# A change to a kernel

A Trainium2 kernel in raw Bass. Each change is traced through the code before it is run; then its result is given, and at the end why.

## The inputs

From the reference program:

~~~python
D_MODEL = 1024
BATCH = 1
SEQ = 512
DEPTH = 1
D_MIX = D_MODEL
D_A = D_MIX // 2
D_B = D_MIX - D_A
HEAD_DIM = 64
N_GROUPS_A = D_A // HEAD_DIM
N_GROUPS_B = D_B // HEAD_DIM
K_SHORT = 3
K_CONFORMER = 31
K_FFN = 3
D_FF = 2816
D_IN = 3 * D_A + 2 * D_B
RMS_EPS = 1e-6
LN_EPS = 1e-5
DEPTH_2 = 2
CHUNK = 64
N_MIXERS = 2
RET_HEADS = 4
RET_DK = D_MODEL // RET_HEADS
RET_DV = 2 * RET_DK
RET_QK = RET_HEADS * RET_DK
RET_VW = RET_HEADS * RET_DV
ROPE_BASE = 10000.0
ATT_HEADS = 16
ATT_DH = D_MODEL // ATT_HEADS
PAST_CHUNKS = 8
BAND_PAST = PAST_CHUNKS * CHUNK
BAND = (PAST_CHUNKS + 1) * CHUNK
MAX_REL = 256
REL_TABLE = MAX_REL + CHUNK
D_FF_2 = 4 * D_MODEL
EPS = 1e-6
_drawn_inputs = setup_inputs
def setup_inputs(seed=0):
    out = dict(first_inputs(seed))
    for name, value in second_inputs(seed + 1).items():
        if name != "x":
            out[name + "_2"] = value
    return out
def setup_inputs(seed=0):
    import zlib
    import numpy as np
    out = dict(_drawn_inputs(seed))
    spreads = {}
    factors = {'ln_b_b': 4.739,
     'ret_gn_g_2': 13.802,
     'att_rel_bias_2': 64.0,
     'mlp_norm_g_2': 4.615,
     'att_w_in_2': 3.485,
     'att_w_out_2': 3.43}
    for name, (base, spread) in spreads.items():
        noise = np.random.default_rng([zlib.crc32(name.encode()), seed]).standard_normal(out[name].shape)
        drawn = base * np.exp(spread * noise) if base else spread * noise
        out[name] = __import__('jax').numpy.asarray(drawn.astype(out[name].dtype))
    for name, factor in factors.items():
        out[name] = (out[name] * factor).astype(out[name].dtype)
    return out
~~~

## The kernel

This version passes the check below. Parts that the changes do not touch are left out, as marked.

~~~python
from contextlib import ExitStack
import concourse.bass as bass
from concourse import mybir
import numpy as np
F32 = mybir.dt.float32
F32R = mybir.dt.float32r
ALU = mybir.AluOpType
ACT = mybir.ActivationFunctionType
P = 128
SEQ = 512
D = 1024
KT = D // P
ST = SEQ // P
HALF = 128
FF = 2816
D_A = 512
# ... lines 17 to 41 left out
MIX_IN_BLOCKS = MIX_UNITS // 2
PARTS_BEHIND = {11: (2, 1, 3), 12: (2, 3, 5), 13: (3, 1, 3), 14: (3, 3, 5)}
# ... lines 44 to 56 stand in the diff
PACKED = 1280
TURNED = ((4, 0, 512), (5, 512, 512), (6, 1024, 256))
# ... lines 59 to 62 left out
BLOCK_KINDS = {"mix": ["raw"] * 14, "ffn": (["raw"] * 8 + list(QUARTERS)) * 2 + ["raw"] * 10, "ret": ["raw"] * 32, "att": ["raw"] * 16,
               "mlp0": (["raw"] * 4 + list(QUARTERS)) * MLP_CHUNKS, "mlp1": (["raw"] * 4 + list(QUARTERS)) * MLP_CHUNKS}
ADDED_TO = {"b11": (0, 0), "b21": (0, 0), "t1": (1, 1), "b22": (0, 1), "t2": (0, 1), "t3": (1, 1), "t4": (1, 0)}
# ... lines 66 to 81 left out
        self.block, self.unit = Count(), Count()
        self.latest = None
    def made(self, sem, k=1):
        self.of[sem].n += k
        self.latest = sem
        return k
    def next(self, sem, k=1):
        self.of[sem].n += k
        return self.of[sem].value()
    def now(self, sem):
        return self.of[sem].value()
# ... lines 93 to 96 left out
        before = [x.n for x in every]
# ... lines 98 to 108 left out
def build(nc, phases, x_in, w_in, w_out, w_gate, w_up, w_down, ret_w_in, ret_w_out, att_w_in,
          att_w_out, w1, w2, rel_bias, params, consts, out):
    ident_c, cos_c, sin_c, decay_c = consts
    x_tiles = x_in.rearrange("(k p) s -> p k s", p=P)
    ctx = ExitStack()
    with ctx:
        def sb(name, shape, dt=F32):
            return ctx.enter_context(nc.sbuf_tensor(name, shape, dt))
# ... lines 117 to 121 left out
        raw = sb("raw", [P, 2, 2048])
        wh = sb("w_hi", [P, 2, 2048], F32R)
# ... lines 124 to 133 left out
        av = sb("att_v", [P, ST, 512], F32R)
        pth = sb("probs_t_hi", [P, PACKED], F32R)
        ptl = sb("probs_t_lo", [P, PACKED], F32R)
        r_bc = sb("r_bc", [P, SEQ])
# ... lines 138 to 140 left out
        ones = sb("ones", [P, P])
# ... lines 142 to 148 left out
        ps = ctx.enter_context(nc.psum_tensor("ps", [P, 8, SEQ], F32))
        bias_dram = nc.dram_tensor("bias_by_query", (ATT_HEADS, P, SEQ), F32).ap()
        bias_rows = nc.dram_tensor("bias_rows", (ATT_HEADS, EXT), F32).ap()
        diag = diag_rows[:, :].rearrange("p (i c) -> p i c", i=ST)
# ... lines 153 to 169 left out
        def first_square(k):
            return ps[:, SQUARE_BANK[k], :] if k in SQUARE_BANK else x_squares[:, k, :]
# ... lines 172 to 186 left out
        def operand(kind, k):
            if kind in ("b21", "t4"):
                cut = slice(0, 256) if kind == "b21" else slice(256, 512)
                return hh[:, k, cut], hl[:, k, cut]
            if kind in ("t1", "t2"):
                cut = slice(0, 256) if kind == "t1" else slice(256, 512)
# ... lines 193 to 195 left out
        def halves_of(block, half):
            return block.rearrange("p (k c) -> p k c", c=256)[:, :, HALF * half:HALF * (half + 1)]
# ... lines 198 to 209 left out
        def sem(name):
            sems.append(ctx.enter_context(nc.semaphore(name)))
            return sems[-1]
        w_landed = [sem(f"w_landed{i}") for i in range(2)]
# ... lines 214 to 229 left out
        w_hi = sem("w_hi")
        w_lo = sem("w_lo")
        unit_done = sem("unit_done")
# ... lines 233 to 236 left out
        hi_made = sem("hi_made")
        curve_made = sem("curve_made")
        to_hi = sem("to_hi")
        to_curve = sem("to_curve")
        stats_in = sem("stats_in")
# ... lines 242 to 250 left out
        dve_step = sem("dve_step")
        x_landed = [sem(f"x_landed{i}") for i in range(X_LOADS)]
# ... lines 253 to 257 left out
        bias_spread = sem("bias_spread")
        tab_landed = sem("tab_landed")
# ... lines 260 to 270 stand in the diff
        short_step = sem("short_step")
        long_scaled = sem("long_scaled")
# ... lines 273 to 285 left out
        block = ctx.enter_context(nc.Block())
# ... lines 287 to 308 left out
        def _(sp):
            c = Counts(sp, sems)
            def load(matrix, k0, nk, c0, width):
                slot = c.block.n % 2
                if c.block.turn is not None:
                    sp.wait_ge(w_lo, 2 * c.block.value(-1) + (lows[2 * raw_blocks[c.block.n - 2] + 2] - 2 * (c.block.n - 1)))
                elif c.block.n > 1:
                    sp.wait_ge(w_lo, lows[2 * raw_blocks[c.block.n - 2] + 2])
                dst = raw[:, slot, 0:nk * width].rearrange("p (k c) -> p k c", k=nk)
                rows = slice(k0, k0 + nk) if isinstance(k0, int) else bass.ds(k0, nk)
                wide = slice(c0, c0 + width) if isinstance(c0, int) else bass.ds(c0, width)
                src = matrix.rearrange("(k p) f -> p k f", p=P)[:, rows, wide]
                sp.dma_start(dst, src).then_inc(w_landed[slot], c.made(w_landed[slot], 16))
                c.block.n += 1
            def load_quarter(matrix, i, q, turn, rows, cols):
                src = matrix.rearrange("(k p) f -> p k f", p=P)
                sp.dma_start(down(turn)[q].rearrange("p (k c) -> p k c", k=4),
                             src[:, i * 8 + rows:i * 8 + 8:2, 512 * cols:512 * (cols + 1)]).then_inc(down_landed[q], 16)
            def outs_k4(matrix, k0):
                for b in range(2):
                    load(matrix, k0, 4, 512 * b, 512)
            def outs_k8(matrix, k0, nk=KT):
                for b in range(4):
# ... lines 332 to 348 stand in the diff
                            load(w_in, 0, KT, c0 + 256 * j, 256)
                    outs_k4(w_out, 0)
                    outs_k4(w_out, 4)
                if f == "ffn":
                    def gate_and_up(i, b):
                        load(w_gate, 0, KT, i * 1024 + 256 * b, 256)
                        load(w_up, 0, KT, i * 1024 + 256 * b, 256)
                    for i in range(2):
# ... lines 357 to 360 left out
                        if i == 0:
                            sp.wait_ge(unit_done, 2 * begins(f))
# ... lines 363 to 366 left out
                        sp.wait_ge(w_lo, lows[2 * (here + 6) + 2])
                        load_quarter(w_down, i, 2, i, 1, 1)
                        sp.wait_ge(w_lo, lows[2 * (here + 7) + 2])
                        load_quarter(w_down, i, 1, i, 0, 1)
                        if i == 0:
                            sp.wait_ge(w_lo, lows[2 * (here + 8 + QUARTERS.index("t1")) + 2])
                            sp.wait_ge(t1_copied, i + 1)
# ... lines 374 to 413 left out
                if f in ("mlp0", "mlp1"):
                    m = int(f[-1])
                    def load_quarters(i):
                        turn = first_turn(f) + i
                        here = begins(f) + 11 * (i - 1)
                        if i == 0:
                            sp.wait_ge(unit_done, 2 * begins(f))
                        else:
                            sp.wait_ge(w_lo, lows[2 * (here + 4 + QUARTERS.index("t1")) + 2])
                            sp.wait_ge(t1_copied, turn)
                        load_quarter(w2[m], i, 0, turn, 0, 0)
                        if i:
                            sp.wait_ge(t2_made, 4 * turn)
                        load_quarter(w2[m], i, 3, turn, 1, 0)
                        if i:
                            sp.wait_ge(t3_made, 2 * turn)
                            sp.wait_ge(w_lo, lows[2 * (here + 4 + QUARTERS.index("t3")) + 2])
                        load_quarter(w2[m], i, 1, turn, 0, 1)
                        load_quarter(w2[m], i, 2, turn, 1, 1)
                    for i in range(MLP_CHUNKS):
                        for b in range(4):
                            if i and b == 2:
                                load_quarters(i)
                            load(w1[m], 0, KT, i * 1024 + 256 * b, 256)
# ... lines 438 to 449 stand in the diff
            c = Counts(pool, sems)
            nc.gpsimd.memset(ones[:, :], 1.0).then_inc(ones_set, 1)
            def low_half(slot, half, signal=w_lo, tiles=slice(None)):
                cut = (slice(None), slot, tiles, slice(HALF * half, HALF * (half + 1)))
                view = [t[:, :, :].rearrange("p s (k c) -> p s k c", c=256)[cut] for t in (wl, raw, wh)]
                nc.gpsimd.tensor_tensor(view[0], view[1], view[2].bitcast(F32), ALU.subtract).then_inc(signal, c.made(signal))
            def next_half(slot, half):
                pool.wait_ge(w_hi, c.next(w_hi))
# ... lines 458 to 466 left out
            def short_filter(t):
# ... lines 468 to 474 left out
                pool.wait_ge(short_step, c.now(short_step))
                nc.gpsimd.tensor_tensor(y, y, r_bc[:, :], ALU.mult).then_inc(short_ready, c.made(short_ready))
# ... lines 477 to 484 stand in the diff
                next_half(u // 2 % 2, u % 2)
                if u in PARTS_BEHIND:
# ... lines 487 to 489 left out
            for b in range(MIX_IN_BLOCKS, n_blocks):
                kind, turn = plan[b], turn_of(b)
                for half in range(2):
# ... lines 493 to 495 left out
                    pool.wait_ge(w_hi, 2 * b + half + 1)
                    source = raw[:, raw_blocks.index(b) % 2, :] if kind == "raw" else down(turn)[HOME[kind]]
                    nc.gpsimd.tensor_tensor(halves_of(wl[:, b % 2, :], half), halves_of(source, half),
                                            halves_of(wh[:, b % 2, :], half).bitcast(F32), ALU.subtract).then_inc(
                        w_lo, c.made(w_lo))
                if kind == "b11":
                    pool.wait_ge(w_lo, lows[2 * b + 2])
                    pool.wait_ge(down_landed[1], 16 * (turn + 1))
                    for cut in (slice(0, 1024), slice(1024, 2048)):
                        nc.gpsimd.tensor_tensor(down(turn)[0][:, cut], down(turn)[1][:, cut], down(turn)[0][:, cut], ALU.subtract).then_inc(t1_made, 1)
                if kind == "b22":
# ... lines 507 to 512 stand in the diff
            banks = [4]
            def product(o, a, b, first, last):
                nc.tensor.matmul(o, a[0], b[0], start=first, stop=False, skip_group_check=True)
                nc.tensor.matmul(o, a[0], b[1], start=False, stop=False, skip_group_check=True)
                return nc.tensor.matmul(o, a[1], b[0], start=False, stop=last, skip_group_check=True)
# ... lines 518 to 589 left out
            def spread(parts=1, signal=stats_done, bank=5):
                for i in range(ST):
                    if parts and i % (ST // parts) == 0:
                        pe.wait_ge(stats_in, c.next(stats_in))
                    mm = nc.tensor.matmul(ps[:, bank, P * i:P * (i + 1)], ones[:, :], diag[:, i, :],
                                          start=True, stop=True, skip_group_check=True)
                mm.then_inc(signal, c.made(signal))
# ... lines 597 to 652 left out
            def quarter(kind, turn, half, banks_of):
# ... lines 654 to 662 left out
                ready = {"b11": a11_ready, "b21": a12_ready, "t4": a12_ready}.get(kind, s_ready)
                for m in range(2):
                    for k in range(4):
                        if half == 0 and m == 0:
                            pe.wait_ge(ready, 4 * turn + k + 1)
# ... lines 668 to 672 left out
            def seven_products(turn):
                n = c.unit.n
                banks_of = {"a": (n % 4, (n + 1) % 4), "c": ((n + 2) % 4, (n + 3) % 4)}
                for kind in QUARTERS:
                    for half in range(2):
# ... lines 678 to 687 stand in the diff
                        unit8(X)
                        for g in taps_after(u):
# ... lines 690 to 692 left out
                            for m in range(2):
                                mm = nc.tensor.matmul(ps[:, 6 + m, :], tap_w[:, g % 4, m, :], upad[:, 2 + m, g:g + SEQ],
                                                      start=g == 0, stop=g == TENSOR_TAPS - 1, skip_group_check=True)
# ... lines 696 to 699 left out
                    for t in range(4):
                        mm = nc.tensor.matmul(ps[:, 5, :], ones[:, :], cacc[:, t, :], start=t == 0, stop=t == 3,
                                              skip_group_check=True)
# ... lines 703 to 785 left out
                if f == "att":
# ... lines 787 to 792 left out
                    def scores(h):
                        if h % 2 == 0:
                            pe.wait_ge(qk_ready, c.next(qk_ready, 2))
                            pe.wait_ge(k_copied[h % 4 // 2], 64 * (h // 4 + 1))
                        t = h % 4 // 2
                        q = (qh, ql)[h % 2][:, t, :]
                        k_hi, k_lo = (ko[:, t, :], ko[:, 2 + t, :]) if h % 2 else (kh[:, t, :], kl[:, t, :])
                        for i in SCORES:
                            bank, at = SCORES[i]
                            n = P * (i + 1)
                            if i == 0 and h:
                                pe.wait_ge(s_taken, ST * h)
                            if i == 1 and h >= 2:
                                pe.wait_ge(pt_ready, pt_before_att + len(TURNED) * (h - 1))
                            nc.tensor.matmul(ps[:, bank, at:at + n], q[:, P * i:P * (i + 1)], k_hi[:, 0:n],
                                             start=True, stop=False, skip_group_check=True)
                            mm = nc.tensor.matmul(ps[:, bank, at:at + n], q[:, P * i:P * (i + 1)], k_lo[:, 0:n],
                                                  start=False, stop=True, skip_group_check=True)
                            if i != 0:
                                mm.then_inc(scores_done, c.made(scores_done))
# ... lines 813 to 844 left out
                    scores(0)
                    unit_v(X)
                    v_units = c.unit.n
                    scores(1)
                    turn(0)
                    for h in range(1, ATT_HEADS):
# ... lines 851 to 858 stand in the diff
                        if s == 1 and h > 1:
                            unit_v(X)
                            v_units = c.unit.n
                        if last_group and s == 1:
                            scores(h + 1)
# ... lines 864 to 880 left out
                    unit4(H, 4, fresh=0, last=(mix_ready, ATT_HEADS))
                    for _ in range(3):
# ... lines 883 to 899 stand in the diff
            def convert(n=1):
                for _ in range(n):
                    place = c.of[w_hi]
                    halves = place.n
                    if place.turn is None and halves >= 2 * n_blocks:
                        return
                    slot, half = halves // 2 % 2, halves % 2
                    kind = "raw" if place.turn is not None else plan[halves // 2]
                    if kind == "raw":
                        r = raw_blocks.index(halves // 2) if place.turn is None else None
                        at = place.value(-(halves % 4)) * 4 + 16 if r is None else 16 * (r // 2 + 1)
                        act.wait_ge(w_landed[slot if r is None else r % 2], at)
                        source = halves_of(raw[:, slot if r is None else r % 2, :], half)
                    else:
                        turn = turn_of(halves // 2)
                        source = psum_half(half) if kind in ("t2", "t4") else halves_of(down(turn)[HOME[kind]], half)
                    if kind in ("b11", "b21", "b22"):
                        act.wait_ge(down_landed[{"b11": 0, "b21": 3, "b22": 2}[kind]], 16 * (turn + 1))
                    if kind == "t1":
                        act.wait_ge(t1_made, 2 * (turn + 1))
                    if kind == "t3":
                        act.wait_ge(t3_made, 2 * (turn + 1))
                    if kind in ("t2", "t4"):
                        act.wait_ge(t2_made, 4 * turn + (2 if kind == "t2" else 4))
                        if half:
                            act.wait_ge(t_lo, 4 * turn + (1 if kind == "t2" else 3))
                    nc.scalar.activation(halves_of(wh[:, slot, :], half), source, ACT.Copy).then_inc(w_hi, c.made(w_hi))
# ... lines 927 to 939 left out
            def prep(d, place, kind, name, row, bank=None):
# ... lines 941 to 943 left out
                signal = last_square if last else curve_made
# ... lines 945 to 980 left out
            def seven_products(turn, prepare=None, beside=None):
                for u in range(14):
# ... lines 983 to 991 left out
                    if prepare and u >= 10:
# ... lines 993 to 995 left out
                        if prepare[0] == "final":
                            act.wait_ge(*c.own())
                            for n in (2 * (u - 10), 2 * (u - 10) + 1):
                                d = LAST_TILES[n]
                                nc.scalar.activation(x[:, d, :], x[:, d, :], ACT.Copy, scale=prow("final_norm_g_2", d)).then_inc(
# ... lines 1001 to 1003 left out
            def value_hi(dst, c0):
# ... lines 1005 to 1010 left out
                last.then_inc(hi_made, c.made(hi_made))
            def spread_bias(n):
                q = P // BIAS_PIECES
                skewed = bass.AP(bias_rows.tensor, P - 1 - q * n, [[EXT, ATT_HEADS], [-1, q], [1, SEQ]])
                act.dma_start(bias_dram[:, q * n:q * (n + 1), :], skewed).then_inc(bias_spread, 16)
            def load_bias(h):
                for p0, n in ((0, 448), (64, SEQ)):
                    act.dma_start(bias[p0:p0 + 64, h % 4, 0:n], bias_dram[h, p0:p0 + 64, 0:n]).then_inc(bias_landed[h % 4], 16)
# ... lines 1019 to 1046 stand in the diff
                nxt = next_prep(f)
                if f == "mix":
                    make_roots()
                    for u in range(MIX_UNITS):
                        after_unit()
                        for g in taps_after(u + 1):
                            for m in range(2):
                                last = nc.scalar.activation(tap_w[:, g % 4, m, :], ident[:, :], ACT.Copy,
# ... lines 1055 to 1139 left out
                if f == "ret":
                    def head(h, prepare=None):
# ... lines 1142 to 1147 left out
                        def v_unit(n):
                            act.wait_ge(unit_done, c.next(unit_done))
                            for s in (2 * n - 4, 2 * n - 3) if n >= 2 else ():
                                last = nc.scalar.activation(hh[:, 4 + s, :], ps[:, s, :], ACT.Copy, scale=rc[:, s:s + 1])
                            if n >= 2:
                                last.then_inc(hi_made, c.made(hi_made))
                            c.unit.n += 1
                            if n % 2:
                                convert(2)
                        for n in range(3):
                            v_unit(n)
                        for j in range(ST):
                            act.wait_ge(to_hi, c.next(to_hi))
                            cut = slice(BY_KEY[j], BY_KEY[j] + SEQ - P * j)
# ... lines 1162 to 1227 left out
                if f == "att":
# ... lines 1229 to 1252 left out
                    def v_unit(n):
                        act.wait_ge(unit_done, c.next(unit_done))
                        for m in range(2):
                            s = 2 * n + m
                            each = ps[:, c.unit.n % banks[0], 256 * m:256 * (m + 1)].rearrange("p (h d) -> p h d", h=4)
                            last = nc.scalar.activation(av_part(s, 0), each, ACT.Copy, scale=rc[:, s:s + 1])
                        last.then_inc(hi_made, c.made(hi_made))
                        c.unit.n += 1
                        if n:
                            convert(2)
                    def exps(h):
                        act.wait_ge(to_curve, c.next(to_curve))
                        for i in range(ST):
                            cut = slice(BY_QUERY[i], BY_QUERY[i] + P * (i + 1))
                            last = nc.scalar.activation(probs[:, h % 2, cut], probs[:, h % 2, cut], ACT.Exp,
                                                        bias=nmx[:, i:i + 1], accum_out=rs[:, i:i + 1])
                        last.then_inc(curve_made, c.made(curve_made))
                        if h + 4 < ATT_HEADS:
                            load_bias(h + 4)
# ... lines 1272 to 1275 left out
                    def mixed_copy(h):
# ... lines 1277 to 1279 left out
                        nc.scalar.activation(mixed[h % 2][64:P, :], ps[64:P, 7, :], ACT.Copy).then_inc(mix_copied, 1)
                    def mixed_hi(h):
                        rows = slice(64 * (h % 2), 64 * (h % 2) + 64)
                        act.wait_ge(mix_added, h + 1)
                        nc.scalar.activation(hh[rows, h // 2, :], mixed[h % 2][rows, :], ACT.Copy).then_inc(hi_made, c.made(hi_made))
# ... lines 1285 to 1296 left out
                    v_unit(0)
                    copy_k_lo(1)
                    exps(0)
                    v_unit(1)
                    exps(1)
                    probs_hi()
                    for h in range(1, ATT_HEADS):
# ... lines 1304 to 1312 stand in the diff
                        if s == 1 and h > 1:
                            v_unit(1)
                        if last_group and s == 1:
                            exps(h + 1)
                            after_unit()
                            mixed_copy(h - 1)
                        else:
# ... lines 1320 to 1324 left out
                            if h + 1 < ATT_HEADS:
                                exps(h + 1)
# ... lines 1327 to 1329 left out
                    mixed_copy(ATT_HEADS - 1)
                    mixed_hi(ATT_HEADS - 1)
# ... lines 1332 to 1342 stand in the diff
            V = nc.vector
            banks = [4]
            def bank():
                return ps[:, c.unit.n % banks[0], :]
            def refine(signal=dve_step):
                dve.wait_ge(curve_made, c.next(curve_made))
# ... lines 1349 to 1356 left out
                V.tensor_tensor(rc, rc, t4, ALU.mult).then_inc(signal, c.made(signal))
                dve.wait_ge(signal, c.now(signal))
            def mean_square(n, eps):
                V.tensor_scalar(ms, ps[:, 4, 0:ST], 1.0 / n, eps, ALU.mult, ALU.add).then_inc(to_curve, c.made(to_curve))
            def diagonals(col, spread=True, parts=1):
                if parts > 1:
# ... lines 1363 to 1368 stand in the diff
                V.tensor_tensor(diag, each, of, ALU.mult).then_inc(stats_in, c.made(stats_in))
                if spread:
                    dve.wait_ge(stats_done, c.next(stats_done))
            def factor_rows():
# ... lines 1373 to 1375 left out
                dve.wait_ge(curve_made, c.next(curve_made))
# ... lines 1377 to 1384 left out
                V.tensor_tensor(r_bc[:, :], rough, t, ALU.mult).then_inc(dve_step, c.made(dve_step))
# ... lines 1386 to 1391 left out
            def factor():
                spread_factor()
                V.tensor_copy(r_bc[:, :], ps[:, 5, :]).then_inc(dve_step, c.made(dve_step))
                dve.wait_ge(dve_step, c.now(dve_step))
            def input_lo(d, name, row):
                dve.wait_ge(hi_made, c.next(hi_made))
                V.scalar_tensor_tensor(xl[:, d, :], x[:, d, :], prow(name, row + d), xh[:, d, :].bitcast(F32),
                                       ALU.mult, ALU.subtract).then_inc(x_ready, c.made(x_ready))
            def start_sums(prepare):
                if prepare[0] == "double":
                    V.memset(r_bc[:, :], 0.0).then_inc(dve_step, c.made(dve_step))
                V.memset(ssq[:, :], 0.0).then_inc(dve_step, c.made(dve_step))
            def sum_squares(place, prepare, last, four=False):
                def add_squares(total, which, signal):
                    dve.wait_ge(curve_made, c.next(curve_made))
                    dve.wait_ge(*c.own())
                    square = ps[:, 4 + place % 4, :] if four else square_bank(place, which)
                    V.tensor_tensor(total[:, :], total[:, :], square, ALU.add).then_inc(
                        signal, c.made(signal))
                if prepare[0] == "double":
                    add_squares(ssq, 0, dve_step)
                    add_squares(r_bc, 1, stats_in if last else dve_step)
                else:
                    add_squares(ssq, 0, stats_in if last else dve_step)
# ... lines 1416 to 1418 left out
            def finish_tile(order, n, prepare, four=False):
                final = prepare[0] == "final"
# ... lines 1421 to 1430 stand in the diff
                else:
                    next_lo(order[n - 1], prepare)
                    next_lo(order[n], prepare)
                    sum_squares(n - 1, prepare, False, four)
                    sum_squares(n, prepare, True, four)
# ... lines 1436 to 1442 left out
            def out_units4(prepare=None, between=None):
                for n, d in enumerate(K4_ORDER):
# ... lines 1445 to 1447 left out
                    signal = unit_taken if m else x_added if prepare else dve_step
                    V.tensor_tensor(x[:, d, :], x[:, d, :], ps[:, 2 * half + m, :], ALU.add).then_inc(signal, c.made(signal))
# ... lines 1450 to 1492 left out
            def seven_products(turn, prepare=None, masks=False):
                n0 = c.unit.n
                block = n0 // 2
                for u in range(14):
                    kind, half = QUARTERS[u // 2], u % 2
                    where = (n0 + half + (0 if kind in IN_A else 2)) % 4
                    cols, rows = ADDED_TO[kind]
# ... lines 1500 to 1512 left out
                    if u == 5:
# ... lines 1514 to 1516 left out
                        if masks:
                            dve.wait_ge(w_lo, lows[2 * (block + 1) + 2])
# ... lines 1519 to 1533 left out
            def hid_lo(k, src):
                dve.wait_ge(hi_made, c.next(hi_made))
                V.tensor_tensor(hl[:, k, :], src, hh[:, k, :].bitcast(F32), ALU.subtract).then_inc(hid_ready, c.made(hid_ready))
            dve.wait_ge(p_landed, 16)
            for d in range(KT):
                dve.wait_ge(x_landed[d * X_LOADS // KT], 16)
                input_lo(d, "norm_mix_g", 0)
                for k in ADDS_AFTER.get(d, ()):
# ... lines 1542 to 1548 stand in the diff
            V.tensor_copy(ext[:, 0:255], ext[:, 255:256].to_broadcast([ATT_HEADS, 255])).then_inc(dve_step, c.made(dve_step))
            V.memset(ext[:, 575:640], 0.0).then_inc(ext_built, c.made(ext_built))
# ... lines 1551 to 1555 left out
            for f in phases:
                nxt = next_prep(f)
                if f == "mix":
                    factor_rows()
                    conv_at = list(FIRST_TAP)
                    def conv(pair, taps):
                        for _ in range(taps):
                            for t in (2 * pair, 2 * pair + 1):
# ... lines 1564 to 1581 left out
                                signal = conv_done if last and t < 2 else dve_step
# ... lines 1583 to 1593 left out
                    for j in range(2):
# ... lines 1595 to 1602 left out
                        for t in range(2):
                            dve.wait_ge(curve_made, c.next(curve_made))
                            u = upad[:, 2 * j + t, PADC:PADC + SEQ]
                            signal = u_ready if (j, t) == (1, 1) else dve_step
# ... lines 1607 to 1635 left out
                    def layer_norm(n):
                        if n == 0:
# ... lines 1638 to 1644 left out
                            for t in (2, 3):
                                dve.wait_ge(dve_step, c.now(dve_step))
                                dve.wait_ge(curve_made, c.next(curve_made))
                                signal = stats_in if t == 3 else dve_step
# ... lines 1649 to 1712 left out
                if f == "ret":
# ... lines 1714 to 1819 left out
                    def v_unit(n):
                        dve.wait_ge(unit_done, c.next(unit_done))
                        dve.wait_ge(hi_made, c.next(hi_made))
                        for s in (2 * n - 4, 2 * n - 3):
                            i = V.scalar_tensor_tensor(hl[:, 4 + s, :], ps[:, s, :], rc[:, s:s + 1], hh[:, 4 + s, :].bitcast(F32),
                                                       ALU.mult, ALU.subtract)
                            if s % 2:
                                i.then_inc(unit_taken, c.made(unit_taken, 3 if n == 2 else 1))
                            else:
                                i.then_inc(dve_step, c.made(dve_step))
                        c.unit.n += 1
# ... lines 1831 to 1860 left out
                if f == "att":
                    banks[0] = 2
                    factor()
                    def value_lo():
                        dve.wait_ge(unit_done, c.next(unit_done))
                        dve.wait_ge(hi_made, c.next(hi_made))
                        half = c.unit.n % 2
                        for m in range(2):
                            s = 2 * half + m
                            signal = unit_taken if m else dve_step
                            each = bank()[:, 256 * m:256 * (m + 1)].rearrange("p (h d) -> p h d", h=4)
                            V.scalar_tensor_tensor(av_part(s, 1), each, rc[:, s:s + 1], av_part(s, 0).bitcast(F32),
                                                   ALU.mult, ALU.subtract).then_inc(signal, c.made(signal))
                        c.unit.n += 1
                    def qk_taken(n):
                        scaled(hval[:, n % 2, :], scale=0.125 if n % 2 == 0 else 1.0)
                    def qk_lo(n, later=0):
# ... lines 1878 to 1884 left out
                        for rows, lo, hi in pairs:
                            signal = qk_ready if rows is high else dve_step
# ... lines 1887 to 1899 left out
                    def normalise(h):
                        dve.wait_ge(curve_made, c.next(curve_made))
                        V.reciprocal(rinv, rs).then_inc(dve_step, c.made(dve_step))
                        dve.wait_ge(dve_step, c.now(dve_step))
                        for i in range(ST):
                            cut = slice(BY_QUERY[i], BY_QUERY[i] + P * (i + 1))
                            signal = p_ready if i == ST - 1 else dve_step
                            V.tensor_scalar(probs[:, h % 2, cut], probs[:, h % 2, cut], rinv[:, i:i + 1], None, ALU.mult).then_inc(signal, c.made(signal))
                    def probs_lo():
                        for bk, at, n in TURNED:
                            dve.wait_ge(hi_made, c.next(hi_made))
                            cut = slice(at, at + n)
                            V.tensor_tensor(ptl[:, cut], ps[:, bk, 0:n], pth[:, cut].bitcast(F32), ALU.subtract).then_inc(pt_ready, c.made(pt_ready))
                    def mixed_add(h):
                        rows = slice(64 * (h % 2), 64 * (h % 2) + 64)
                        dve.wait_ge(mix_copied, h + 1)
                        V.tensor_tensor(mixed[h % 2][rows, :], ps[0:64, 7, :], mixed[h % 2][64:P, :], ALU.add).then_inc(mix_added, 1)
                    def mixed_lo(h):
                        rows = slice(64 * (h % 2), 64 * (h % 2) + 64)
# ... lines 1919 to 1922 left out
                    def out_narrow(n):
                        dve.wait_ge(unit_done, c.next(unit_done))
                        for m in range(2):
                            d = K4_ORDER[2 * n + m]
                            signal = unit_taken if m else dve_step
                            V.tensor_tensor(x[:, d, :], x[:, d, :], ps[:, m, :], ALU.add).then_inc(signal, c.made(signal))
# ... lines 1929 to 1945 left out
                    value_lo()
                    normalise(1)
                    probs_lo()
                    for h in range(1, ATT_HEADS):
                        s, last_group = h % 4, h >= ATT_HEADS - 4
                        if s == 0:
# ... lines 1952 to 1960 stand in the diff
                        if s == 1 and h > 1:
                            value_lo()
                        if last_group and s == 1:
# ... lines 1964 to 1966 left out
                            normalise(h + 1)
# ... lines 1968 to 1974 left out
                        else:
# ... lines 1976 to 1982 left out
                            normalise(h + 1)
# ... lines 1984 to 1987 left out
                    mixed_lo(ATT_HEADS - 1)
                    banks[0] = 4
# ... lines 1990 to 2001 stand in the diff
def constants():
    half = D // RET_HEADS // 2
# ... lines 2004 to 2037 left out
~~~

## The check

Each version is built for the chip and then run in the instruction-level simulator with its race detector on. The run must end, and the outputs must be finite and agree with the reference within bounds. A version can fail by a data race, a semaphore race, a deadlock, NaN or inf, wrong values, a read of memory that it has not written, or a refusal by the build. The simulator fills memory that was never written with NaN and refuses most reads of bytes that still belong to an earlier tile. The race detector takes semaphore waits and drains, with what follows from them, as order. Queue order serves between TensorE's matmuls and transposes, except in the row-tile case below; on another engine it does not order a compute instruction's write after an earlier compute instruction's read, whatever the distance. It also counts as data races, when nothing orders them, two engines on one PSUM bank and 32-partition quadrant, reads included; two matmuls from different row tiles of one tiling mode into one bank and quadrant; and two Pool instructions in which different Q7 cores both read or both write the same 16 partitions, the cores being counted from each operand's start partition. A wait on an engine's compute instruction covers its earlier compute instructions. Most reads of SBUF or PSUM bytes last written under another tensor's name are refused, padding included.

## Change 1, to the kernel above

~~~diff
--- before.py
+++ after.py
@@ -44,13 +44,14 @@
 SHORT_BEHIND = {16: 0, 17: 1, 18: 2, 19: 3}
 LONG_BEHIND = {8: 2, 9: 3}
 APAD_BEHIND = {13: 0, 14: 1, 15: 2, 16: 3}
+SQUARES_AFTER = {1: (0,), 3: (1, 2), 5: (3, 4), 7: (5, 6, 7)}
 ADDS_AFTER = {7: (1, 2, 3, 4, 5, 6, 7)}
-SQUARE_BANK = {k: 4 + (k - 1) % 4 for k in range(1, KT)}
+SQUARE_BANK = {1: 4, 2: 2, 3: 3, 4: 5, 5: 6, 6: 7, 7: 4}
 CONV_BANK = [5, 4, 5, 4]
 X_LOADS = 4
-WARM_FIRST = 14
-X_BY_SP = (2, 3)
-OUT_PIECES = ((0, 0, KT), (1, 0, KT), (2, 0, KT), (3, 0, KT // 2), (3, KT // 2, KT))
+WARM_FIRST = 9
+OUT_BY_POOL = (7,)
+OUT_BY_SP = (0, 1, 2, 3, 4, 5, 6)
 SUMMED = KT - 2
 BY_KEY = [0, 640, 1024, 512]
 BY_QUERY = [0, 1024, 128, 512]
@@ -260,11 +261,11 @@
         out_ready = sem("out_ready")
         out_stored = sem("out_stored")
         ones_set = sem("ones_set")
+        r_copied = sem("r_copied")
         r_spread = sem("r_spread")
         last_square = sem("last_square")
+        pool_ready = sem("pool_ready")
         u_ready = sem("u_ready")
-        first_landed = sem("first_landed")
-        first_hi = sem("first_hi")
         first_lo = sem("first_lo")
         squares_read = sem("squares_read")
         part_made = sem("part_made")
@@ -332,17 +333,11 @@
                     load(matrix, k0, nk, 256 * b, 256)
             for f in phases:
                 if f == "mix":
-                    first = raw[:, 0, :].rearrange("p (k c) -> p k c", k=KT)
-                    block = w_in.rearrange("(k p) f -> p k f", p=P)[:, :, 3 * D_A:3 * D_A + 256]
-                    sp.dma_start(first[:, 0:4, :], block[:, 0:4, :]).then_inc(first_landed, 16)
-                    sp.dma_start(first[:, 4:8, :], block[:, 4:8, :]).then_inc(w_landed[0], c.made(w_landed[0], 16))
-                    c.block.n += 1
-                    n = KT // X_LOADS
-                    for i in X_BY_SP:
-                        sp.dma_start(x[:, n * i:n * (i + 1), :], x_tiles[:, n * i:n * (i + 1), :]).then_inc(x_landed[i], 16)
                     for j in range(2):
-                        if j:
-                            load(w_in, 0, KT, 3 * D_A + 256 * j, 256)
+                        load(w_in, 0, KT, 3 * D_A + 256 * j, 256)
+                        if j == 0:
+                            n = KT // X_LOADS
+                            sp.dma_start(x[:, 0:n, :], x_tiles[:, 0:n, :]).then_inc(x_landed[0], 16)
                         load(w_in, 0, KT, 4 * D_A + 256 * j, 256)
                     for c0 in (0, 2 * D_A, D_A):
                         for j in range(2):
@@ -438,12 +433,9 @@
                         if i == 0:
                             load_quarters(0)
             assert c.block.n == len(raw_blocks)
-            out_tiles = out.rearrange("(k p) s -> p k s", p=P)
-            for ready, (i, first, _) in enumerate(OUT_PIECES):
-                if first == 0:
-                    sp.wait_ge(out_ready, ready + 1)
-                    cut = (slice(None), slice(0, KT // 2), slice(P * i, P * (i + 1)))
-                    sp.dma_start(out_tiles[cut], x[cut]).then_inc(out_stored, 16)
+            for ready, n in enumerate(OUT_BY_SP):
+                sp.wait_ge(out_ready, ready + 1)
+                sp.dma_start(out[P * n:P * (n + 1), :], x[:, n, :]).then_inc(out_stored, 16)
             sp.wait_ge(out_stored, 16 * KT)
         @block.gpsimd
         def _(pool):
@@ -477,8 +469,6 @@
             for signal, tiles in ((first_lo, slice(0, KT // 2)), (w_lo, slice(KT // 2, KT))):
                 for half in range(2):
                     if signal is first_lo:
-                        pool.wait_ge(first_hi, half + 1)
-                    else:
                         pool.wait_ge(w_hi, c.next(w_hi))
                     low_half(0, half, signal, tiles)
             for u in range(2, MIX_UNITS):
@@ -507,6 +497,9 @@
                     pool.wait_ge(t1_made, 2 * (turn + 1))
                     for cut in (slice(0, 1024), slice(1024, 2048)):
                         nc.gpsimd.tensor_tensor(down(turn)[1][:, cut], down(turn)[2][:, cut], down(turn)[1][:, cut], ALU.subtract).then_inc(t3_made, 1)
+            pool.wait_ge(r_copied, 1)
+            for n in OUT_BY_POOL:
+                nc.gpsimd.tensor_tensor(x[:, n, :], x[:, n, :], r_bc[:, :], ALU.mult).then_inc(pool_ready, 1)
         @block.tensor
         def _(pe):
             c = Counts(pe, sems)
@@ -678,10 +671,12 @@
                         quarter(kind, turn, half, banks_of)
             order = NATURAL
             pe.wait_ge(ones_set, 1)
+            pe.wait_ge(w_landed[0], 16)
             keep_warm(WARM_FIRST)
             for f in phases:
                 if f == "mix":
                     unit_pair(X, order=order, ready=x_ready, fresh=True, early=first_lo)
+                    pe.wait_ge(squares_read, 2)
                     unit8(X, between=sums)
                     unit8(X)
                     for u in range(4, MIX_UNITS):
@@ -851,8 +846,8 @@
                         s, last_group = h % 4, h >= ATT_HEADS - 4
                         if s == 0:
                             qk_unit(3)
+                            scores(h + 1)
                             unit_v(X)
-                            scores(h + 1)
                             mix(h - 1)
                             turn(h)
                             continue
@@ -883,17 +878,15 @@
                         unit4(H, 4)
                     order = K4_ORDER
             last_stats()
-            for i in range(ST):
-                pe.wait_ge(stats_in, c.next(stats_in))
-                nc.tensor.matmul(ps[:, 4 + i, 0:P], ones[:, :], diag[:, i, :], start=True, stop=True,
-                                 skip_group_check=True).then_inc(r_spread, 1)
+            spread(ST, r_spread)
+            spread(0, r_spread, 6)
         @block.scalar
         def _(act):
             c = Counts(act, sems)
             act.dma_start(prm[:, :], params).then_inc(p_landed, 16)
             for i in range(X_LOADS):
                 n = KT // X_LOADS
-                if i not in X_BY_SP:
+                if i:
                     act.dma_start(x[:, n * i:n * (i + 1), :], x_tiles[:, n * i:n * (i + 1), :]).then_inc(x_landed[i], 16)
             act.dma_start(ident[:, :], ident_c).then_inc(c_landed, 16)
             act.dma_start(ext[:, 255:575], rel_bias).then_inc(ext_landed, 16)
@@ -1019,28 +1012,18 @@
             act.wait_ge(ones_set, 1)
             nc.scalar.activation(cols[:, 0:1], ones[:, 0:1], ACT.Copy).then_inc(act_step, c.made(act_step))
             banks = [4]
-            def first_rows(rows, half, signal):
-                cut = (slice(None), slice(4 * rows, 4 * rows + 4), slice(None))
-                nc.scalar.activation(halves_of(wh[:, 0, :], half)[cut], halves_of(raw[:, 0, :], half)[cut], ACT.Copy).then_inc(
-                    signal, c.made(signal))
-            act.wait_ge(first_landed, 16)
-            first_rows(0, 0, first_hi)
+            convert(2)
             act.wait_ge(p_landed, 16)
             for d in range(KT):
-                if d == 2:
-                    first_rows(0, 1, first_hi)
-                if d == 4:
-                    act.wait_ge(w_landed[0], 16)
-                    first_rows(1, 0, w_hi)
-                    first_rows(1, 1, w_hi)
                 act.wait_ge(x_landed[d * X_LOADS // KT], 16)
                 nc.scalar.activation(xh[:, d, :], x[:, d, :], ACT.Copy, scale=prow("norm_mix_g", d)).then_inc(
                     hi_made, c.made(hi_made))
-            convert(2)
-            for k in range(KT):
-                if k >= 5:
-                    act.wait_ge(squares_read, k - 4)
-                nc.scalar.activation(first_square(k), x[:, k, :], ACT.Square).then_inc(curve_made, c.made(curve_made))
+                if d == KT - 1:
+                    convert(2)
+                for k in SQUARES_AFTER.get(d, ()):
+                    if k == KT - 1:
+                        act.wait_ge(squares_read, 1)
+                    nc.scalar.activation(first_square(k), x[:, k, :], ACT.Square).then_inc(curve_made, c.made(curve_made))
             act.wait_ge(ext_built, 1)
             act.dma_start(bias_rows, ext[:, :]).then_inc(ext_stored, 16)
             for f in phases:
@@ -1304,9 +1287,9 @@
                         s, last_group = h % 4, h >= ATT_HEADS - 4
                         if s == 0:
                             qk_unit(3)
+                            exps(h + 1)
+                            v_unit(0)
                             mixed_copy(h - 1)
-                            v_unit(0)
-                            exps(h + 1)
                             probs_hi()
                             mixed_hi(h - 1)
                             continue
@@ -1332,11 +1315,12 @@
                     banks[0] = 4
                     out_units4(nxt)
             make_root()
-            for ready, (i, _, end) in enumerate(OUT_PIECES):
-                if end == KT:
-                    act.wait_ge(out_ready, ready + 1)
-                    cut = (slice(None), slice(KT // 2, KT), slice(P * i, P * (i + 1)))
-                    act.dma_start(out.rearrange("(k p) s -> p k s", p=P)[cut], x[cut]).then_inc(out_stored, 16)
+            act.wait_ge(hi_made, c.now(hi_made))
+            act.wait_ge(r_spread, 2)
+            nc.scalar.activation(r_bc[:, :], ps[:, 6, :], ACT.Copy).then_inc(r_copied, 1)
+            for done, n in enumerate(OUT_BY_POOL):
+                act.wait_ge(pool_ready, done + 1)
+                act.dma_start(out[P * n:P * (n + 1), :], x[:, n, :]).then_inc(out_stored, 16)
         @block.vector
         def _(dve):
             c = Counts(dve, sems)
@@ -1363,6 +1347,7 @@
                     for i in range(ST):
                         V.tensor_scalar(diag[:, i, :], ident[:, :], col[:, i:i + 1], None, ALU.mult).then_inc(
                             stats_in, c.made(stats_in))
+                    dve.wait_ge(r_spread, 1)
                     return
                 each = bass.AP(ident[:, :].tensor, ident[:, :].offset, [ident[:, :].ap[0], [0, ST], [1, P]])
                 of = bass.AP(col.tensor, col.offset, [col.ap[0], [1, ST], [0, P]])
@@ -1421,10 +1406,8 @@
                 if n == 0:
                     start_sums(prepare)
                 elif final:
-                    if n < SUMMED:
-                        sum_squares(n - 1, prepare, False, four)
-                    if n == SUMMED - 1:
-                        sum_squares(n, prepare, True, four)
+                    if n <= SUMMED:
+                        sum_squares(n - 1, prepare, n == SUMMED, four)
                 elif n < KT - 1:
                     sum_squares(n - 1, prepare, False, four)
                     next_lo(order[n - 1], prepare)
@@ -1542,7 +1525,7 @@
                     dve.wait_ge(curve_made, c.next(curve_made, 2 if k == 1 else 1))
                     dve.wait_ge(*c.own())
                     so_far = x_squares[:, 0, :] if k == 1 else ssq[:, :]
-                    signal = stats_in if k == KT - 1 else squares_read if k in (1, 2, 3) else dve_step
+                    signal = stats_in if k == KT - 1 else squares_read if k in (1, 3) else dve_step
                     V.tensor_tensor(ssq[:, :], so_far, first_square(k), ALU.add).then_inc(signal, c.made(signal))
             dve.wait_ge(*c.own())
             dve.wait_ge(ext_landed, 16)
@@ -1952,9 +1935,9 @@
                             qk_taken(3)
                             maxima(h + 1)
                             qk_lo(3)
+                            normalise(h + 1)
+                            value_lo()
                             mixed_add(h - 1)
-                            value_lo()
-                            normalise(h + 1)
                             probs_lo()
                             mixed_lo(h - 1)
                             continue
@@ -1990,12 +1973,8 @@
                     out_units4(nxt)
             dve.wait_ge(hi_made, c.next(hi_made, KT))
             spread_factor(ST)
-            for i, first, end in OUT_PIECES:
-                dve.wait_ge(r_spread, i + 1)
-                each = ps[:, 4 + i, 0:P]
-                each = bass.AP(each.tensor, each.offset, [each.ap[0], [0, end - first], [1, P]])
-                cut = x[:, first:end, P * i:P * (i + 1)]
-                V.tensor_tensor(cut, cut, each, ALU.mult).then_inc(out_ready, 1)
+            for n in OUT_BY_SP:
+                V.tensor_tensor(x[:, n, :], x[:, n, :], ps[:, 5, :], ALU.mult).then_inc(out_ready, 1)
 PHASES = ["mix", "ffn", "ret", "mlp0", "att", "mlp1"]
 WEIGHTS = ["w_in", "w_out", "w_gate", "w_up", "w_down", "ret_w_in_2", "ret_w_out_2", "att_w_in_2",
            "att_rel_bias_2", "att_w_out_2", "mlp_w1_2", "mlp_w2_2"]
~~~

### Trace

1. The diff, hunk by hunk.
 - Constants: `SQUARES_AFTER` is new. `SQUARE_BANK` becomes 4,2,3,5,6,7,4 for k=1..7. `WARM_FIRST` is 9. `OUT_BY_POOL`/`OUT_BY_SP` replace `OUT_PIECES`.
 - Semaphores: `r_copied` and `pool_ready` come in, `first_landed` and `first_hi` go.
 - SP start: whole block loads, with x tiles 0..1 on SP.
 - SP end: stores of `x[:, n, :]`, n=0..6.
 - Pool start: `w_hi` waits move to the `first_lo` passes. Pool end: tile 7 times `r_bc`.
 - PE start: waits on `w_landed[0]` and `squares_read`.
 - PE, ACT and DVE in att, branch `s == 0`: scores/exps/normalise go ahead of the value unit, and on ACT and DVE the value unit goes ahead of `mixed_copy`/`mixed_add`.
 - PE end: two spreads, banks 5 and 6.
 - ACT start: x loads 1..3, `convert(2)` first, squares interleaved. ACT end: copy of bank 6 to `r_bc`, one store.
 - DVE: `r_spread` wait in `diagonals`, `sum_squares` timing, `squares_read` at k=1 and 3, final multiplies.

2. First weight block. SP's first load gives `w_landed[0]` 16. ACT's `convert(2)` has r=0 and at=16//1*(0+1)=16, then writes both halves of `wh[:, 0, :]`, so `w_hi` is 1 then 2. Pool waits 1, 2 in the `first_lo` passes. Do the `w_lo` passes lack a wait? They subtract k tiles 4..7 of the same halves, and `convert` wrote all eight k tiles, so `w_hi` 2 covers them. PE's `w_landed[0]` wait at 16 can be met only by block 0, because block 2's load first waits on `w_lo` behind it. This closes.

3. x loads. SP increments `x_landed[0]`; ACT, under `if i:`, increments 1, 2, 3. After d=1 square 0 is made, after d=3 squares 1, 2, after d=5 squares 3, 4, after d=7 squares 5, 6, 7. Each tile k has landed because k ≤ d. `curve_made` still runs in the order k=0..7.

4. Square banks. k=7 reuses bank 4 of k=1; ACT waits `squares_read` 1, and DVE makes that at k=1. DVE's k=1 add needs `curve_made` 2 only, so there is no cycle. Banks 2 and 3 now hold squares 2 and 3. Units 0 and 1 take banks 0 and 1, and PE then has `pe.wait_ge(squares_read, 2)`, met at k=3. DVE waits its own latest add before each next one, so the k=2 read is covered too. Question: does `keep_warm` write bank 2 or 3? Its body is left out, so nothing is charged.

5. Final factor. `spread(ST, r_spread)` waits `stats_in` four times, writes bank 5 and increments once; `spread(0, r_spread, 6)` increments to 2. DVE waits 1 and reads bank 5; ACT waits 2 and reads bank 6. These banks differ. ACT's `r_bc` write follows DVE's last `stats_in`, hence all earlier DVE uses of `r_bc`. Pool's multiply reads `x[:, 7, :]` after `r_copied`, which ACT makes after waiting its own `hi_made`. All operands are SBUF, so Pool may take them. Stores: 7 from SP and 1 from ACT, 128 = `16 * KT`. DVE leaves tile 7 alone.

6. `sum_squares` in the final case. Before: n=1..5 add 0..4, and n=5 adds 5 as last. After: n=1..6 add 0..5, last at n=6. It is still six adds and one `stats_in`.

7. Att, `s == 0`, first at h=4: can it hang? PE order is `qk_unit(3)`, `scores(5)`, `unit_v`, `mix(3)`, `turn(4)`. `scores(5)` needs `s_taken` 20, which maxima of heads 0..4 give, and `pt_ready` through head 3; both belong to earlier trips. Then DVE's `maxima(5)`, ACT's `exps(5)`, DVE's `normalise(5)`, ACT's `v_unit(0)` and DVE's `value_lo()` follow in matching order. `hi_made` producers (value, probs, mixed) and their consumers keep one order. No cycle shows in the printed lines.

8. Same branch: what does `v_unit(0)` overwrite? It waits only `act.wait_ge(unit_done, c.next(unit_done))`, then writes `av_part(s, 0)` for that unit's two key tiles. `value_lo` writes `av_part(s, 1)`. Size: `av` is `[P, ST, 512]`, 2048 elements per partition. One part is 4 heads by 64, 256 elements; two parts by four s make 2048. `av` therefore holds exactly one group of four heads, and `av_part` takes no group argument.

9. Who still reads the old group? At h=4 PE issues `unit_v(X)` for heads 4..7, then `mix(h - 1)`, which is `mix(3)` and belongs to heads 0..3. `v_units` is set in the printed lines after the `s == 1` unit and not in this branch, which agrees with `mix(3)` working on the older values. The body of `mix` is left out, but `av` is the only value store printed, and head 3's 512 keys span the s tiles being rewritten.

10. What ordered it before? ACT ran `mixed_copy(h - 1)` first; it reads `ps[64:P, 7, :]`, the product of `mix(3)`, so the copy, and `v_unit(0)` behind it, came after the mix. DVE likewise ran `mixed_add` before `value_lo`. Now `v_unit(0)` starts on `unit_done` of the unit that PE issues before `mix(3)`. Could an earlier wait cover it? `exps(5)` waits `to_curve` from `maxima(5)`, fed by `scores(5)`, which PE issues before `mix(3)`. Nothing on ACT's path follows the mix. The Trainium skill's overview page says the engines run in parallel and synchronise only through semaphores, so PE's read and ACT's write of `av` are unordered. `value_lo` on DVE has the same exposure, since `mixed_add` moved behind it.

11. Weighing. The start-up and output hunks close on their waits; only `keep_warm`'s bank stays unseen. The att reorder drops the order between `mix(3)` reading `av` and the next group's values being written there, at h=4, 8 and 12. Values could also go wrong, but the detector meets the unordered access first. The forecast is a data race.

Verdict before the run: it fails with a data race (chance of passing: 6 in 100).

### Result

The version failed with a data race.

~~~text
RaceCondition: Single-core race (core 0)
WRITE(att_v) without proper synchronization with prior op READ(att_v) which is PE instruction #6978, but this WRITE is only synchronized with PE instructions through #6976.
Prior Instruction I-8677 :  PE Matmult out=[dt.float32@ps_set+3584:[[4096, 128], [1, 512]]] in=[dt.float32r@probs_t_lo_set:[[1280, 128], [1, 512]], dt.float32r@att_v_set+384:[[2048, 128], [1, 128]]] start_tensor_calc=False stop_tensor_calc=False tile_size=(128, 128) tile_position=(0, 0) 
Current Instruction I-13937 : ACT Activation wait:S[unit_done]>=271 out=[dt.float32r@att_v_set:[[2048, 128], [128, 4], [1, 64]]] in=[dt.float32@ps_set:[[4096, 128], [1, 256]], 0, dt.float32@cols_set+8:[[64, 128], [1, 1]], 0] func=ActivationFunctionType.Copy 
~~~

## Trying a fix

Steps 8 to 10 found it: the ACT write under `unit_done` >= 271 is `v_unit(0)`, synchronised with PE only through #6976, while `Matmult` #6978 of a mix reads `att_v`. A repair that orders the writes through `mixed_copy` and `mixed_add` again must put them back before both value writes, leaving exps and normalise ahead.

~~~diff
--- before.py
+++ after.py
@@ -1289,6 +1289,6 @@
                             qk_unit(3)
                             exps(h + 1)
+                            mixed_copy(h - 1)
                             v_unit(0)
-                            mixed_copy(h - 1)
                             probs_hi()
                             mixed_hi(h - 1)
@@ -1937,6 +1937,6 @@
                             qk_lo(3)
                             normalise(h + 1)
+                            mixed_add(h - 1)
                             value_lo()
-                            mixed_add(h - 1)
                             probs_lo()
                             mixed_lo(h - 1)
~~~

Each value write again follows a wait on the finished mix: ACT through `mixed_copy`, DVE through `mix_copied`. `hi_made` keeps the order value, probs, mixed on both sides, and PE reaches `mix(h - 1)` without needing the new unit taken, so no cycle shows. `scores(h + 1)`, `exps` and `normalise` stay first. The remaining risk is a fault hidden in later phases, chiefly the final squares or spreads, whose left-out lines give their bank waits. Chance of passing: 85 in 100.

The patched version passed the check.

The run confirms that the two swaps clear the race and that nothing else in the check fails; the patched version was not run on a chip. It cures the fault and gives up only the value unit's place ahead of `mixed_copy` and `mixed_add`. The try's "must" is too strong for `mixed_add`: `value_lo` has `dve.wait_ge(hi_made, c.next(hi_made))`, which likely orders it behind `v_unit(0)` already. The DVE swap was not tested alone.

## Why change 1 failed

The deciding rule comes from the message: a write needs synchronisation with the earlier read, and a wait on a unit that PE issued before the mix does not give it. Before the change, `mixed_copy(h - 1)`, whose wait is left out, stood ahead of the refill on ScalarE and supplied that order.

A chip would be exposed too: the Trainium skill's overview says engines run in parallel and unsynced access to the same memory is a real hazard. No run on a chip shows whether wrong values would follow.

The trace in hindsight. The forecast was right. Step 10 decided it, with step 8's sizing of `av` and step 9's pairing of `mix(3)` with the next group's write; all three hold.

Step 9 rested on the left-out body of `mix`, and the message's read of `att_v_set+384` into bank 7 (3584 = 7 × 512) bears it out. Step 10 rested on the left-out wait of `mixed_copy`; the pass of the patched version agrees with it. Step 4 left `keep_warm`'s bank open; the patched version keeps that hunk, and the check has no complaint there. Step 10's second exposure, `value_lo`, is not in the message. It holds for change 1: its `hi_made` wait likely ties it to `v_unit(0)`, which is itself not ordered behind the mix there.

To carry over. When a refill of a single-buffered operand is moved ahead of a copy of the product, check whether that copy's wait was the only thing ordering the refill after the matmuls that still read the old contents.
